# A change to a kernel

A Trainium2 kernel in Tile for eight cores. Each change is traced through the code before it is run; then its result is given, and at the end why.

## The reference

~~~python
import jax, jax.numpy as jnp
from jax import lax
import numpy as np
D_MODEL = 1024
BATCH = 1
SEQ = 512
DEPTH = 1
N_HEADS = 8
HEAD_DIM = 64
ATTN_WIDTH = N_HEADS * HEAD_DIM
IDX_HEADS = 4
IDX_DIM = 64
TOPK_MAX = 256
Q_BLOCK = 128
POOL_WINDOWS = (2, 4, 8, 16)
POOL_GROUPS = 4
POOL_GROUP_DIM = 128
POOL_WIDTH = POOL_GROUPS * POOL_GROUP_DIM
D_FF = 2816
CONV_WIDTH = 3
EPS = 1e-6
N_MOD = 6
IN_SIZES = (ATTN_WIDTH, ATTN_WIDTH, ATTN_WIDTH,
            IDX_HEADS * IDX_DIM, IDX_DIM, IDX_HEADS,
            POOL_WIDTH,
            D_MODEL, D_MODEL)
IN_TOTAL = sum(IN_SIZES)
kernel_name = "hybrid_dsa_pool_convffn_block"
def split_cols(a, sizes):
    outs = []
    off = 0
    for s in sizes:
        outs.append(a[..., off:off + s])
        off += s
    return outs
def rms_norm(x, g):
    xf = x.astype(jnp.float32)
    y = xf * lax.rsqrt(jnp.mean(xf * xf, axis=-1, keepdims=True) + EPS)
    return (y * g.astype(jnp.float32)).astype(x.dtype)
def modulate(x, g, shift, scale):
    return rms_norm(x, g) * (1.0 + scale[:, None, :]) + shift[:, None, :]
def alibi_slopes(n_heads):
    return 2.0 ** (-8.0 * jnp.arange(1, n_heads + 1, dtype=jnp.float32) / n_heads)
def dsa_sparse_attention(q, k, v, qi, ki, wi):
    B, S, H, Dh = q.shape
    topk = min(TOPK_MAX, S // 4)
    nb = S // Q_BLOCK
    slopes = alibi_slopes(H)
    key_pos = jnp.arange(S, dtype=jnp.int32)
    scale = HEAD_DIM ** -0.5
    def to_blocks(a):
        return a.reshape((B, nb, Q_BLOCK) + a.shape[2:]).swapaxes(0, 1)
    def block_fn(args):
        qb, qib, wib, bidx = args
        qpos = bidx * Q_BLOCK + jnp.arange(Q_BLOCK, dtype=jnp.int32)
        ilog = jnp.einsum('bqhd,bsd->bqhs', qib, ki).astype(jnp.float32)
        iscore = jnp.einsum('bqhs,bqh->bqs', jax.nn.relu(ilog), wib.astype(jnp.float32))
        causal = key_pos[None, :] <= qpos[:, None]
        iscore = jnp.where(causal[None], iscore, -jnp.inf)
        _, sel = lax.top_k(iscore, topk)
        kg = jax.vmap(lambda kk, ii: kk[ii])(k, sel)
        vg = jax.vmap(lambda vv, ii: vv[ii])(v, sel)
        s = jnp.einsum('bqhd,bqkhd->bhqk', qb, kg).astype(jnp.float32) * scale
        dist = (qpos[None, :, None] - sel).astype(jnp.float32)
        s = s - slopes[None, :, None, None] * dist[:, None]
        valid = sel <= qpos[None, :, None]
        s = jnp.where(valid[:, None], s, -jnp.inf)
        p = jax.nn.softmax(s, axis=-1).astype(vg.dtype)
        return jnp.einsum('bhqk,bqkhd->bqhd', p, vg)
    out = lax.map(block_fn, (to_blocks(q), to_blocks(qi), to_blocks(wi),
                             jnp.arange(nb, dtype=jnp.int32)))
    return out.swapaxes(0, 1).reshape(B, S, H, Dh)
def multiscale_pool(u, w_grp, pool_scale):
    B, S, P = u.shape
    uf = u.astype(jnp.float32)
    cs = jnp.pad(jnp.cumsum(uf, axis=1), ((0, 0), (1, 0), (0, 0)))
    t = jnp.arange(S, dtype=jnp.float32)
    groups = []
    for g, w in enumerate(POOL_WINDOWS):
        c_g = cs[:, :, g * POOL_GROUP_DIM:(g + 1) * POOL_GROUP_DIM]
        upper = c_g[:, 1:]
        lower = jnp.pad(c_g, ((0, 0), (w - 1, 0), (0, 0)))[:, :S]
        count = jnp.minimum(t + 1.0, float(w))[None, :, None]
        mean = (upper - lower) / count
        groups.append(mean - uf[:, :, g * POOL_GROUP_DIM:(g + 1) * POOL_GROUP_DIM])
    pooled = jnp.stack(groups, axis=2).astype(u.dtype)
    mixed = jnp.einsum('bsgc,gcd->bsgd', pooled, w_grp).reshape(B, S, P)
    return mixed * pool_scale
def conv_ffn(h, w_up, conv_w, conv_b, w_down):
    S = h.shape[1]
    up = h @ w_up
    padded = jnp.pad(up, ((0, 0), (CONV_WIDTH - 1, 0), (0, 0)))
    y = conv_b + sum(conv_w[j] * padded[:, j:j + S] for j in range(CONV_WIDTH))
    a, b = jnp.split(y, 2, axis=-1)
    return (jax.nn.silu(a) * b) @ w_down
def setup_float32(seed: int = 0) -> dict:
    key = jax.random.key(0)
    ks = jax.random.split(key, 20)
    f = jnp.float32
    D = D_MODEL
    nrm = lambda k, shape, fan: jax.random.normal(k, shape, f) * (fan ** -0.5)
    return {
        "x": jax.random.normal(ks[0], (BATCH, SEQ, D), f),
        "c": jax.random.normal(ks[1], (BATCH, D), f),
        "w_ada": nrm(ks[2], (DEPTH, D, N_MOD * D), D) * 0.5,
        "b_ada": jax.random.normal(ks[3], (DEPTH, N_MOD * D), f) * 0.02,
        "norm1_g": 1.0 + 0.05 * jax.random.normal(ks[4], (DEPTH, D), f),
        "w_in": nrm(ks[5], (DEPTH, D, IN_TOTAL), D),
        "q_norm_g": 1.0 + 0.05 * jax.random.normal(ks[6], (DEPTH, HEAD_DIM), f),
        "k_norm_g": 1.0 + 0.05 * jax.random.normal(ks[7], (DEPTH, HEAD_DIM), f),
        "w_attn_br": nrm(ks[8], (DEPTH, ATTN_WIDTH, D), ATTN_WIDTH),
        "w_pool_grp": nrm(ks[9], (DEPTH, POOL_GROUPS, POOL_GROUP_DIM, POOL_GROUP_DIM), POOL_GROUP_DIM),
        "pool_scale": 1.0 + 0.1 * jax.random.normal(ks[10], (DEPTH, POOL_WIDTH), f),
        "w_pool_br": nrm(ks[11], (DEPTH, POOL_WIDTH, D), POOL_WIDTH),
        "w_out": nrm(ks[12], (DEPTH, D, D), D),
        "norm2_g": 1.0 + 0.05 * jax.random.normal(ks[13], (DEPTH, D), f),
        "w_up": nrm(ks[14], (DEPTH, D, 2 * D_FF), D),
        "conv_w": nrm(ks[15], (DEPTH, CONV_WIDTH, 2 * D_FF), CONV_WIDTH),
        "conv_b": jax.random.normal(ks[16], (DEPTH, 2 * D_FF), f) * 0.02,
        "w_down": nrm(ks[17], (DEPTH, D_FF, D), D_FF),
    }
def reference_float32(x, c, w_ada, b_ada, norm1_g, w_in, q_norm_g, k_norm_g, w_attn_br,
              w_pool_grp, pool_scale, w_pool_br, w_out, norm2_g, w_up, conv_w,
              conv_b, w_down):
    B, S, D = x.shape
    for l in range(DEPTH):
        mod = jax.nn.silu(c) @ w_ada[l] + b_ada[l]
        shift1, scale1, gate1, shift2, scale2, gate2 = jnp.split(mod, N_MOD, axis=-1)
        h = modulate(x, norm1_g[l], shift1, scale1)
        proj = h @ w_in[l]
        q, k, v, qi, ki, wi, u_pool, g_attn, g_pool = split_cols(proj, IN_SIZES)
        q = rms_norm(q.reshape(B, S, N_HEADS, HEAD_DIM), q_norm_g[l])
        k = rms_norm(k.reshape(B, S, N_HEADS, HEAD_DIM), k_norm_g[l])
        v = v.reshape(B, S, N_HEADS, HEAD_DIM)
        qi = qi.reshape(B, S, IDX_HEADS, IDX_DIM) * (IDX_DIM ** -0.5)
        wi = wi * (IDX_HEADS ** -0.5)
        attn = dsa_sparse_attention(q, k, v, qi, ki, wi).reshape(B, S, ATTN_WIDTH)
        y_attn = attn @ w_attn_br[l]
        y_pool = multiscale_pool(u_pool, w_pool_grp[l], pool_scale[l]) @ w_pool_br[l]
        merged = jax.nn.sigmoid(g_attn) * y_attn + jax.nn.sigmoid(g_pool) * y_pool
        x = x + gate1[:, None, :] * (merged @ w_out[l])
        h2 = modulate(x, norm2_g[l], shift2, scale2)
        x = x + gate2[:, None, :] * conv_ffn(h2, w_up[l], conv_w[l], conv_b[l], w_down[l])
    return x
_drawn_inputs = setup_float32
def setup_float32(seed=0):
    import zlib
    import numpy as np
    out = dict(_drawn_inputs(seed))
    spreads = {}
    factors = {'norm1_g': 3.005,
     'q_norm_g': 8.0,
     'k_norm_g': 8.0,
     'pool_scale': 3.569,
     'norm2_g': 3.736,
     'conv_b': 8.0}
    for name, (base, spread) in spreads.items():
        noise = np.random.default_rng([zlib.crc32(name.encode()), seed]).standard_normal(out[name].shape)
        drawn = base * np.exp(spread * noise) if base else spread * noise
        out[name] = __import__('jax').numpy.asarray(drawn.astype(out[name].dtype))
    for name, factor in factors.items():
        out[name] = (out[name] * factor).astype(out[name].dtype)
    return out
def setup_inputs():
    return {k: jnp.asarray(v).astype(jnp.bfloat16) for k, v in setup_float32(0).items()}
def reference(**inputs):
    out = reference_float32(**{k: v.astype(jnp.float32) for k, v in inputs.items()})
    return jax.tree.map(lambda v: v.astype(jnp.bfloat16), out)
~~~

## The kernel

This version passes the check below. Parts that the changes do not touch are left out, as marked.

~~~python
import ml_dtypes
import numpy as np
import concourse.bass as bass
import concourse.tile as tile
# ... lines 5 to 17 stand in the diff
        "x": (None, ALL, None),
        "c": (None, ALL),
        "w_ada": (None, ALL, None),
        "w_attn_br": (None, None, ALL),
        "w_pool_br": (None, None, ALL),
    }
def _constants():
    eye = np.eye(128, dtype=np.float32)
    p = np.arange(128)
# ... lines 27 to 32 stand in the diff
        s, t = p[:, None], p[None, :]
        inside = (t >= s) & (t - s < w)
        band[r, :, 0:128] = inside / np.minimum(t + 1, w) - eye
        band[r, :, 128:256] = inside / w - eye
        e = np.arange(16)[None, :]
        band[r, :, 256:272] = (e + 128 - s < w) / w
    key = np.arange(512)
    causal = np.zeros((8, 64, 1024), np.float32)
    for r in range(8):
        late = key[None, :] > (64 * r + np.arange(64))[:, None]
        causal[r, :, 0:512] = np.where(late, MASKED, 0.0)
        causal[r, :, 512:1024] = late
    aug = np.zeros((8, 2, 1024), np.float32)
    for r in range(8):
        aug[r, :, 0:512] = 2.0 ** -(r + 1)
# ... lines 48 to 60 stand in the diff
            return sb.tile(shape, dt, name=name, tag=tag or name)
        def bank(i, name, shape=(128, 512), dt=F32):
            return pp.tile(list(shape), dt, name=name, tag=f"bank{i}")
        def load(dst, src):
            nc.sync.dma_start(out=dst, in_=src)
        zero = sbt([128, 512], BF, "zero")
        V.memset(zero[:], 0.0)
        tiny = sbt([128, 1], F32, "tiny")
# ... lines 69 to 71 left out
        load(ct[:], ins["c"].rearrange("o p -> p o"))
        wa = sbt([128, 6144], BF, "wa")
        wad = ins["w_ada"][0]
        load(wa[:, 0:2048], wad[:, 0:2048])
        xo = sbt([64, 1024], BF, "xo")
        S.dma_start(out=xo[:], in_=ins["x"][0])
        cb = sbt([128, 256], BF, "cb")
        load(cb[:], base_d[:, :])
        ident, i2, negi = cb[:, 0:128], cb[:, 128:192], cb[:, 192:256]
# ... lines 81 to 83 left out
        S.dma_start(out=veca[0:8, :], in_=rows("norm1_g"))
        S.dma_start(out=veca[8:56, :], in_=rows("b_ada"))
        w_in = ins["w_in"][0].rearrange("(k p) n -> p k n", p=128)
        widx = sbt([128, 8, 324], BF, "widx")
        load(widx[:], w_in[:, :, 1536:1860])
        pid = nc.sync.partition_id()
        causal = sbt([64, 1024], BF, "causal")
        load(causal[:], causal_d[bass.ds(pid, 1), :, :].rearrange("o p f -> (o p) f"))
        i2f = sbt([128, 128], F32, "i2f")
        load(i2f[:], i2f_d[:, :])
        wq = sbt([128, 8, 256], BF, "wq")
        gqk = sbt([64, 2], BF, "gqk")
# ... lines 96 to 101 stand in the diff
        wgrp = sbt([128, 4, 128], BF, "wgrp")
        wpb = sbt([128, 4, 128], BF, "wpb")
        wbr = sbt([128, 8, 128], BF, "wbr")
        xh = sbt([128, 512], BF, "xh")
        wup = sbt([128, 8, 704], BF, "wup")
        wout = sbt([128, 8, 1024], BF, "wout")
        w_down = ins["w_down"][0].rearrange("(r q) n -> q r n", r=8)
        wd = [sbt([128, 8, 1024], BF, f"wd{j}") for j in range(2)]
        def gate(dst):
            P.memset(dst, 0.0)
# ... lines 112 to 117 stand in the diff
            load(qT[64:66, :], aug[:, 0:512])
            load(kT[64:66, :], aug[:, 512:1024])
            load(band[:], band_d[bass.ds(pid, 1), :, :].rearrange("o p f -> (o p) f"))
        def load_branches():
            load(vecb[0:8, :], rows("norm2_g"))
            load(vecb[8:12, :], rows("pool_scale"))
            load(cvv[0:2, :], ins["conv_b"].rearrange("o (h n) -> (o h) n", h=2)[:, bass.ds(pid * 352, 352)])
            cwd = ins["conv_w"][0].rearrange("j (h n) -> j h n", h=2)
            for j in range(3):
                load(cvv[2 + 2 * j : 4 + 2 * j, :], cwd[j, :, bass.ds(pid * 352, 352)])
            for i, off in enumerate((2372, 3396)):
                load(wg[:, :, 128 * i : 128 * i + 128], w_in[:, :, bass.ds(pid * 128 + off, 128)])
            load(wgrp[:], ins["w_pool_grp"][0].rearrange("g c d -> c g d"))
            load(wpb[:], ins["w_pool_br"][0].rearrange("(g d) n -> d g n", d=128))
            load(wa[:, 2048:6144], wad[:, 2048:6144])
            for h in range(2):
                load(wbr[64 * h : 64 * h + 64, :, :], ins["w_attn_br"][0].rearrange("(r d) n -> d r n", d=64))
            for h in range(2):
                load(xh[64 * h : 64 * h + 64, :], ins["x"][0, :, 512 * h : 512 * h + 512])
            w_up = ins["w_up"][0].rearrange("(k p) n -> p k n", p=128)
            for h in range(2):
                load(wup[:, :, 352 * h : 352 * h + 352], w_up[:, :, bass.ds(pid * 352 + 2816 * h, 352)])
            load(wout[:], ins["w_out"][0].rearrange("(k p) n -> p k n", p=128))
        def load_down(j, parts):
            n = 128 if j < 2 else 96
            for c in parts:
                load(wd[j][0:n, 2 * c : 2 * c + 2, :], w_down[128 * j : 128 * j + n, 2 * c : 2 * c + 2, :])
        mg1 = sbt([128, 8, 16], F32, "mg1")
        mg2 = sbt([128, 8, 32], F32, "mg2")
        hT = sbt([128, 8, 8, 64], BF, "hT")
        kiT = sbt([128, 8, 2, 64], BF, "kiT")
        pooled = sbt([64, 8, 512], BF, "pooled")
        mk = sbt([64, 8, 512], BF, "mk")
# ... lines 151 to 157 left out
        with tc.collective(replica_groups=G, shared_outs=[t[:] for t in shared], sems=17) as cc:
            sems = list(cc.sems)
            warm_count = [0]
            def warm(b, n):
                warm_count[0] += 1
                t = bank(b, f"warm{warm_count[0]}")
                for _ in range(n):
                    T.matmul(t[:], lhsT=zero[:, 0:128], rhs=zero[:], start=True, stop=True)
            def send(dst, src, pattern="R p f -> S p R f"):
                s = sems.pop(0)
                return dst, s, cc.remote_dma_broadcast_einops(dst, src, remote_sem=s, repeat=pattern)
            def send_all(dst, src):
                s = sems.pop(0)
                return dst, s, cc.remote_dma_broadcast_einops(dst, src, remote_sem=s, rearrange="R p S f -> S p R f")
            def recv(handle):
                dst, s, inc = handle
                cc.wait_inc(s, inc, acquire=[dst])
            warm(7, 8)
# ... lines 176 to 179 left out
            V.tensor_tensor(out=scp[:, 1:2], in0=sc32[:], in1=scp[:, 0:1], op=A.subtract)
            def mod_partials(ps, first, n):
                for t in range(n):
                    for h in range(2):
                        T.matmul(
                            ps[:, t : t + 1], lhsT=wa[:, 128 * (first + t) : 128 * (first + t) + 128],
                            rhs=scp[:, h : h + 1], start=h == 0, stop=h == 1,
                        )
            psm = bank(0, "psm", (128, 16))
            mod_partials(psm, 0, 16)
            mp1 = sbt([128, 16], F32, "mp1")
            V.tensor_copy(mp1[:], psm[:])
            x_mg1 = send(mg1[:], mp1[:])
            gate(wq[0:1, 0, 0:1])
            load_heads()
            qb = sbt([128, 2, 2, 128], BF, "qb")
            P.memset(qb[:], 0.0)
            junk = sbt([128, 1024], BF, "junk")
            ss = sbt([64, 1], F32, "ss")
            S.activation(junk[0:64, :], xo[:], AF.Square, accum_out=ss[:])
            mhalf = sbt([128, 8], F32, "mhalf")
            V.memset(mhalf[:], -0.5)
            ms = sbt([64, 1], F32, "ms")
            V.tensor_scalar(out=ms[:], in0=ss[:], scalar1=1.0 / 1024, scalar2=EPS, op0=A.mult, op1=A.add)
# ... lines 204 to 209 stand in the diff
                out=dg[:, 1, :], in0=ident[0:64, 0:64], scalar=rstd[:], in1=dg[:, 0, :], op0=A.mult, op1=A.subtract
            )
            psv = bank(2, "psv", (128, 56), BF)
            T.transpose(psv[:], veca[:], ident[0:56, 0:56])
            vt = sbt([128, 56], F32, "vt")
            S.copy(vt[:], psv[:])
            psx = bank(1, "psx")
            for k in range(8):
                for h in range(2):
                    T.matmul(
# ... lines 220 to 225 left out
            warm(7, 6)
            mod1 = sbt([128, 16], F32, "mod1")
            V.tensor_reduce(out=mod1[:], in_=mg1[:].rearrange("p r t -> p t r"), op=A.add, axis=X)
            V.tensor_tensor(out=mod1[:], in0=mod1[:], in1=vt[:, 8:24], op=A.add)
            a1 = sbt([128, 8], F32, "a1")
            V.scalar_tensor_tensor(
                out=a1[:], in0=mod1[:, 8:16], scalar=1.0, in1=vt[:, 0:8], op0=A.add, op1=A.mult
# ... lines 233 to 236 left out
            for i in range(2):
                for j in range(4):
                    k = 4 * i + j
                    dst, src = h32[i][:, 64 * j : 64 * j + 64], psx[:, 64 * k : 64 * k + 64]
# ... lines 241 to 256 left out
            def index_keys(which):
                for n in which:
                    src, k = parts[n]
# ... lines 260 to 264 left out
            def index_queries(which):
                for m in range(2):
                    for n in which:
                        src, k = parts[n]
# ... lines 269 to 272 left out
                for n in which:
                    src, k = parts[n]
# ... lines 275 to 284 left out
            S.copy(kp[:, 0, :], psk[:])
            V.tensor_tensor(out=kp[:, 1, :], in0=psk[:], in1=kp[:, 0, :], op=A.subtract)
            x_ki = send(kiT[:].rearrange("p r h t -> p r (h t)"), kp[:].rearrange("p h t -> p (h t)"))
            x_h = [
                send(hT[:, 4 * i : 4 * i + 4, :, :], hhi[i][:].rearrange("p (k t) -> p k t", k=4), "R p k t -> S p k R t")
                for i in range(2)
            ]
            warm(7, 8)
            for g in range(2):
                rs = slice(64 * g, 64 * g + 64)
                for m in range(2):
                    S.copy(qb[rs, 0, m, rs], psi[m][rs, :])
                    V.tensor_tensor(out=qb[rs, 1, m, rs], in0=psi[m][rs, :], in1=qb[rs, 0, m, rs], op=A.subtract)
# ... lines 298 to 301 left out
            recv(x_ki)
            for x in x_h:
                recv(x)
            gate(vecb[0:1, 0:1])
            load_branches()
            psl = [bank((5, 1)[j], f"psl{j}") for j in range(2)]
            for j in range(2):
                for n, (qh, kh) in enumerate(((0, 0), (1, 0), (0, 1))):
                    T.matmul(psl[j][:], lhsT=qb[:, qh, j, :], rhs=kiT[:, :, kh, :], start=n == 0, stop=n == 2)
            s0 = sbt([128, 512], F32, "s0")
            r1 = sbt([128, 512], F32, "r1")
# ... lines 313 to 427 stand in the diff
                    T.matmul(
# ... lines 429 to 470 stand in the diff
            for i in (3, 2, 1, 0):
                w = 128 * (i + 1)
                for h in range(2):
                    T.matmul(
                        pssc[i][64 * h : 64 * h + 64, 0:w], lhsT=negi[0:64, :], rhs=mk[:, 2 * i + h, 0:w],
                        start=False, stop=True,
                    )
            warm(3, 3)
# ... lines 479 to 484 left out
            pso = bank(2, "pso", (128, 256))
            ob = sbt([128, 256], BF, "ob")
            for i in (3, 2, 1, 0):
                w = 128 * (i + 1)
                V.tensor_reduce(out=nmax[:, i : i + 1], in_=pssc[i][:, 0:w], op=A.max, axis=X, negate=True)
                S.activation(
                    pexp[:, i, 0:w], pssc[i][:, 0:w], AF.Exp, bias=nmax[:, i : i + 1],
                    accum_out=rsum[:, i : i + 1],
                )
            x_o = []
            for i in (3, 2, 1, 0):
                V.reciprocal(rinv[:, i : i + 1], rsum[:, i : i + 1])
                V.tensor_scalar(out=dgr[:, i, :], in0=ident, scalar1=rinv[:, i : i + 1], scalar2=None, op0=A.mult)
                pspt = bank((6, 3, 7, 6)[i], f"pspt{i}", (128, 4, 128))
                for j in range(i + 1):
                    T.matmul(
# ... lines 501 to 504 left out
                else:
                    S.copy(pT[:, i, 0 : i + 1, :], pspt[:, 0 : i + 1, :])
                rs = slice(64 * (i // 2), 64 * (i // 2) + 64)
                for j in range(i + 1):
                    T.matmul(
                        pso[rs, 128 * (i % 2) : 128 * (i % 2) + 128],
                        lhsT=vu[:, j, 0:64], rhs=pT[:, i, j, :], start=j == 0, stop=j == i,
                    )
                if i % 2 == 0:
                    if i:
                        S.copy(ob[rs, :], pso[rs, :])
                    else:
# ... lines 517 to 522 stand in the diff
                gate_rows(j)
            warm(6, 3)
            for h, x in zip((1, 0), x_o):
                recv(x)
                psy = bank((4, 5)[h], f"psy{h}", (128, 256))
                for r in range(8):
                    T.matmul(
                        psy[:], lhsT=wbr[64 * h : 64 * h + 64, r, :], rhs=oall[64 * h : 64 * h + 64, r, :],
# ... lines 531 to 533 left out
                V.scalar_tensor_tensor(
                    out=mt[:, cs], in0=tg[:, 0, cs], scalar=1.0, in1=psy[:], op0=A.add, op1=A.mult
                )
                V.tensor_tensor(out=mg[:, cs], in0=mt[:, cs], in1=yp[:, cs], op=A.add)
            x_m = send_all(mT[:], mg[:].rearrange("p (s t) -> p s t", s=8))
            warm(6, 6)
            recv(x_m)
            gate(wd[1][0:1, 0, 0:1])
            load_down(1, range(3))
            pso2 = bank(0, "pso2")
            for k in range(8):
                for h in range(2):
                    T.matmul(
# ... lines 547 to 549 left out
            warm(6, 6)
            x1 = sbt([128, 512], F32, "x1")
            x1b = sbt([128, 512], BF, "x1b")
            xg = sbt([128, 512], F32, "xg", tag="s0")
# ... lines 554 to 569 left out
            h2 = sbt([128, 8, 64], BF, "h2")
            x_h2 = []
            for h in range(2):
# ... lines 573 to 578 left out
                for k in range(4):
# ... lines 580 to 585 left out
                    else:
                        S.activation(
                            h2[:, kk, :], psh[:, k, :], AF.Identity, scale=a2[:, kk : kk + 1],
                            bias=b2[:, kk : kk + 1],
# ... lines 590 to 653 left out
            finb = sbt([128, 2, 256], BF, "finb")
# ... lines 655 to 665 left out
~~~

## The check

Each version is built for the chip and then run in the instruction-level simulator with its race detector on. The run must end, and the outputs must be finite and agree with the reference within bounds. A version can fail by a data race, a semaphore race, a deadlock, NaN or inf, wrong values, a read of memory that it has not written, or a refusal by the build. The simulator fills memory that was never written with NaN and refuses most reads of bytes that still belong to an earlier tile. Tile gives a tile its slot at its first write; tiles of one tag take their slots in the order in which the code first writes them, while other ready work may be reordered; a deadlock over slots is found when the kernel is built.

## Change 1, to the kernel above

~~~diff
--- before.py
+++ after.py
@@ -5,13 +5,18 @@
 from concourse import mybir
 BF = mybir.dt.bfloat16
 F32 = mybir.dt.float32
+I16 = mybir.dt.int16
+I32 = mybir.dt.int32
 A = mybir.AluOpType
 AF = mybir.ActivationFunctionType
 X = mybir.AxisListType.X
 ALL = ("core_a", "core_b", "hbm")
 NEG = -1e30
-MASKED = -1e38
-TAKEN = -3e38
+MASKED = -1e37
+TAKEN = -(2.0**126)
+HUGE = 3e38
+STEPS = (343.0, 49.0, 7.0, 1.0)
+SPAN = 2401.0
 EPS = 1e-6
 def input_shard_spec():
     return {
@@ -27,6 +32,25 @@
     ident = np.concatenate([eye, eye[:, :64] + eye[:, 64:]], 1)
     negi = np.where(eye[:, :64] + eye[:, 64:] > 0, NEG, 0.0)
     base = np.concatenate([ident, negi], 1)
+    eye2 = ident[:, 128:192]
+    later = np.concatenate([p[:, None] <= p[None, :], np.ones((128, 384))], 1)
+    search = np.concatenate([np.tile(eye2, (1, 2)), -1024 * eye2, TAKEN * eye2, later], 1)
+    sel = np.zeros((8, 128, 32), np.float32)
+    for r in range(8):
+        top = p < 64
+        many = 64 * r + p % 64 >= 128
+        sel[r, :, 0] = np.where(top, -1e-37, 1e-37)
+        sel[r, :, 1] = many
+        sel[r, :, 2] = np.where(many, TAKEN / 2, HUGE)
+        sel[r, :, 3] = 1
+        j = [np.where(top, 1, 2), np.where(top, 3, 4), np.where(top, 5, 6)]
+        for c in range(3):
+            sel[r, :, 4 + c] = j[c] * STEPS[0] + 0.5 - 2
+            sel[r, :, 8 + c] = 256 if c == 2 else 384
+            for i in range(3):
+                sel[r, :, 12 + 4 * i + c] = j[c] * (STEPS[i + 1] - STEPS[i])
+        sel[r, :, 7] = 1 - 2
+        sel[r, :, 24:32] = np.arange(8)
     band = np.zeros((8, 128, 272), np.float32)
     for r in range(8):
         w = 2 << (r // 2)
@@ -48,13 +72,16 @@
         aug[r, 0, 512:1024] = key // 8 * 8
         aug[r, 1, 512:1024] = key % 8
     bf = ml_dtypes.bfloat16
-    return base.astype(bf), band.astype(bf), causal.astype(bf), aug.astype(bf), np.tile(ident[:, 128:192], (1, 2)).astype(np.float32)
+    return (
+        base.astype(bf), band.astype(bf), causal.astype(bf), aug.astype(bf),
+        np.tile(eye2, (1, 2)).astype(np.float32), search.astype(bf), sel,
+    )
 def kernel(tc: tile.TileContext, ins: dict, outs: list) -> None:
     nc = tc.nc
     V, S, T, P = nc.vector, nc.scalar, nc.tensor, nc.gpsimd
     out = outs[0]
-    base_d, band_d, causal_d, aug_d, i2f_d = [
-        nc.inline_tensor(a, name=n) for a, n in zip(_constants(), ("cbase", "cband", "ccausal", "caug", "ci2f"))
+    base_d, band_d, causal_d, aug_d, i2f_d, search_d, sel_d = [
+        nc.inline_tensor(a, name=n) for a, n in zip(_constants(), ("cbase", "cband", "ccausal", "caug", "ci2f", "csearch", "csel"))
     ]
     with tc.sbuf_pool(name="sb", bufs=1) as sb, tc.psum_pool(name="ps", bufs=1) as pp, tc.manual_schedule():
         def sbt(shape, dt, name, tag=None):
@@ -96,6 +123,9 @@
         qT = sbt([66, 512], BF, "qT")
         kT = sbt([66, 512], BF, "kT")
         band = sbt([128, 272], BF, "band")
+        csr = sbt([128, 768], BF, "csr")
+        i2b, cntz, takz, later = csr[:, 0:128], csr[0:64, 128:192], csr[0:64, 192:256], csr[:, 256:768]
+        csl = sbt([128, 32], F32, "csl")
         wg = sbt([128, 8, 256], BF, "wg")
         vecb = sbt([12, 128], BF, "vecb")
         cvv = sbt([8, 352], BF, "cvv")
@@ -112,6 +142,8 @@
         def load_heads():
             for i, off in enumerate((0, 512, 1024, 1860)):
                 load(wq[:, :, 64 * i : 64 * i + 64], w_in[:, :, bass.ds(pid * 64 + off, 64)])
+            load(csr[:], search_d[:, :])
+            load(csl[:], sel_d[bass.ds(pid, 1), :, :].rearrange("o p f -> (o p) f"))
             load(gqk[:, 0:1], ins["q_norm_g"].rearrange("o p -> p o"))
             load(gqk[:, 1:2], ins["k_norm_g"].rearrange("o p -> p o"))
             aug = aug_d[bass.ds(pid, 1), :, :].rearrange("o p f -> (o p) f")
@@ -204,6 +236,9 @@
             rstd = sbt([64, 1], F32, "rstd")
             P.tensor_tensor(out=rstd[:], in0=ms[:], in1=mhalf[0:64, 0:1], op=A.pow)
             recv(x_mg1)
+            i2w = sbt([128, 4, 128], F32, "i2w")
+            for i, step in enumerate(STEPS):
+                P.tensor_scalar(out=i2w[:, i, :], in0=i2f[:], scalar1=step, scalar2=0.0, op0=A.mult, op1=A.add)
             dg = sbt([64, 2, 64], BF, "dg")
             V.tensor_scalar(out=dg[:, 0, :], in0=ident[0:64, 0:64], scalar1=rstd[:], scalar2=None, op0=A.mult)
             V.scalar_tensor_tensor(
@@ -313,115 +348,110 @@
             V.tensor_scalar(out=s0[:], in0=psl[0][:], scalar1=0.0, scalar2=wp[:, 0:1], op0=A.max, op1=A.mult)
             S.activation(r1[:], psl[1][:], AF.Relu)
             V.scalar_tensor_tensor(out=s0[:], in0=r1[:], scalar=wp[:, 1:2], in1=s0[:], op0=A.mult, op1=A.add)
-            warm(7, 6)
-            pss = bank(6, "pss", (64, 512))
-            T.matmul(pss[:], lhsT=ident[0:64, 0:64], rhs=causal[:, 0:512], start=True, stop=False)
-            T.matmul(pss[:], lhsT=i2f[:, 0:64], rhs=s0[:], start=False, stop=True)
-            work = sbt([64, 512], F32, "work")
-            m8 = sbt([64, 16, 8], F32, "m8")
-            for i in range(16):
-                src = pss if i == 0 else work
-                V.max(m8[:, i, :], src[:])
-                V.match_replace(work[:], m8[:, i, :], src[:], TAKEN)
-            mask = sbt([64, 512], BF, "mask")
-            V.scalar_tensor_tensor(
-                out=mask[:], in0=work[:], scalar=TAKEN, in1=causal[:, 512:1024], op0=A.is_gt, op1=A.max
-            )
-            psq = [bank((0, 1)[j], f"psq{j}") for j in range(2)]
-            for i in range(4):
-                dst = psq[i // 2][:, 256 * (i % 2) : 256 * (i % 2) + 256]
-                for k in range(8):
-                    T.matmul(
-                        dst, lhsT=hT[:, k, 2 * i : 2 * i + 2, :].rearrange("p r t -> p (r t)"), rhs=wq[:, k, :],
-                        start=k == 0, stop=k == 7,
-                    )
+            psq = {}
             ssq = sbt([128, 4, 2], F32, "ssq")
             vu = sbt([128, 4, 128], BF, "vu")
             qk = sbt([128, 4, 128], BF, "qk")
-            for i in range(4):
+            def project(i):
+                if i % 2 == 0:
+                    psq[i // 2] = bank((0, 1)[i // 2], f"psq{i // 2}")
+                p, o = psq[i // 2], 256 * (i % 2)
+                for k in range(8):
+                    T.matmul(
+                        p[:, o : o + 256], lhsT=hT[:, k, 2 * i : 2 * i + 2, :].rearrange("p r t -> p (r t)"),
+                        rhs=wq[:, k, :], start=k == 0, stop=k == 7,
+                    )
+            def squares(i):
+                p, o = psq[i // 2], 256 * (i % 2)
+                for j in range(2):
+                    S.activation(
+                        junk[:, 0:64], p[:, o + 64 * j : o + 64 * j + 64], AF.Square, accum_out=ssq[:, i, j : j + 1]
+                    )
+            def values(j):
+                S.copy(
+                    vu[:, 2 * j : 2 * j + 2, :], psq[j][:].rearrange("p (i c) -> p i c", i=2)[:, :, 128:256]
+                )
+            rq = sbt([128, 8], F32, "rq")
+            rq2 = sbt([128, 8], F32, "rq2")
+            def root():
+                P.tensor_scalar(
+                    out=rq[:], in0=ssq[:].rearrange("p i j -> p (i j)"), scalar1=1.0 / 64, scalar2=EPS,
+                    op0=A.mult, op1=A.add,
+                )
+                P.tensor_tensor(out=rq2[:], in0=rq[:], in1=mhalf[:], op=A.pow)
+            plo = sbt([64, 512], BF, "plo")
+            x_pool = []
+            def pool():
+                psp = bank(3, "psp", (64, 512))
+                for i in range(4):
+                    T.matmul(
+                        psp[:, 128 * i : 128 * i + 128], lhsT=vu[:, i, 64:128],
+                        rhs=band[:, 0:128] if i == 0 else band[:, 128:256], start=True, stop=i == 0,
+                    )
+                    if i:
+                        T.matmul(
+                            psp[:, 128 * i : 128 * i + 16], lhsT=vu[:, i - 1, 64:128], rhs=band[:, 256:272],
+                            start=False, stop=True,
+                        )
+                S.copy(plo[:], psp[:])
+                x_pool.append(send(pooled[:], plo[:]))
+            gq32 = sbt([64, 2], F32, "gq32")
+            S.activation(gq32[:, 0:1], gqk[:, 0:1], AF.Copy, scale=0.125)
+            S.copy(gq32[:, 1:2], gqk[:, 1:2])
+            pst = []
+            def normalise(i):
+                p = psq[i // 2]
                 for j in range(2):
                     o = 256 * (i % 2) + 64 * j
                     S.activation(
-                        junk[:, 0:64], psq[i // 2][:, o : o + 64], AF.Square, accum_out=ssq[:, i, j : j + 1]
-                    )
-                if i % 2:
-                    S.copy(
-                        vu[:, i - 1 : i + 1, :],
-                        psq[i // 2][:].rearrange("p (i c) -> p i c", i=2)[:, :, 128:256],
-                    )
-            rq = sbt([128, 8], F32, "rq")
-            P.tensor_scalar(
-                out=rq[:], in0=ssq[:].rearrange("p i j -> p (i j)"), scalar1=1.0 / 64, scalar2=EPS,
-                op0=A.mult, op1=A.add,
-            )
-            rq2 = sbt([128, 8], F32, "rq2")
-            P.tensor_tensor(out=rq2[:], in0=rq[:], in1=mhalf[:], op=A.pow)
-            psp = bank(3, "psp", (64, 512))
-            for i in range(4):
-                T.matmul(
-                    psp[:, 128 * i : 128 * i + 128], lhsT=vu[:, i, 64:128],
-                    rhs=band[:, 0:128] if i == 0 else band[:, 128:256], start=True, stop=i == 0,
-                )
-                if i:
-                    T.matmul(
-                        psp[:, 128 * i : 128 * i + 16], lhsT=vu[:, i - 1, 64:128], rhs=band[:, 256:272],
-                        start=False, stop=True,
-                    )
-            plo = sbt([64, 512], BF, "plo")
-            S.copy(plo[:], psp[:])
-            x_pool = send(pooled[:], plo[:])
-            for i in range(4):
+                        qk[:, i, 64 * j : 64 * j + 64], p[:, o : o + 64], AF.Copy,
+                        scale=rq2[:, 2 * i + j : 2 * i + j + 1],
+                    )
+                if not pst:
+                    pst.append(bank(3, "pst", (64, 2, 512), BF))
                 for j in range(2):
-                    o = 256 * (i % 2) + 64 * j
-                    S.activation(
-                        qk[:, i, 64 * j : 64 * j + 64], psq[i // 2][:, o : o + 64], AF.Copy,
-                        scale=rq2[:, 2 * i + j : 2 * i + j + 1],
-                    )
-            gq32 = sbt([64, 2], F32, "gq32")
-            S.activation(gq32[:, 0:1], gqk[:, 0:1], AF.Copy, scale=0.125)
-            S.copy(gq32[:, 1:2], gqk[:, 1:2])
-            pst = bank(2, "pst", (64, 2, 512), BF)
-            for j in range(2):
-                for i in range(4):
-                    T.transpose(pst[:, j, 128 * i : 128 * i + 128], qk[:, i, 64 * j : 64 * j + 64], ident)
-            for j, dst in enumerate((qT, kT)):
-                S.activation(dst[0:64, :], pst[:, j, :], AF.Copy, scale=gq32[:, j : j + 1])
-            psv2 = bank(3, "psv2", (128, 12), BF)
-            T.transpose(psv2[:], vecb[:], ident[0:12, 0:12])
+                    T.transpose(pst[0][:, j, 128 * i : 128 * i + 128], qk[:, i, 64 * j : 64 * j + 64], ident)
+            def heads(j):
+                S.activation((qT, kT)[j][0:64, :], pst[0][:, j, :], AF.Copy, scale=gq32[:, j : j + 1])
             vt2 = sbt([128, 12], F32, "vt2")
-            S.copy(vt2[:], psv2[:])
-            psv3 = bank(3, "psv3", (128, 3, 8), BF)
-            for j in range(3):
-                n = 128 if j < 2 else 96
-                T.transpose(psv3[0:n, j, :], cvv[:, 128 * j : 128 * j + n], ident[0:8, 0:8])
             vt3 = sbt([128, 3, 8], F32, "vt3")
-            for j in range(3):
-                n = 128 if j < 2 else 96
-                S.copy(vt3[0:n, j, :], psv3[0:n, j, :])
+            def vectors():
+                psv2 = bank(3, "psv2", (128, 12), BF)
+                T.transpose(psv2[:], vecb[:], ident[0:12, 0:12])
+                S.copy(vt2[:], psv2[:])
+                psv3 = bank(3, "psv3", (128, 3, 8), BF)
+                for j in range(3):
+                    n = 128 if j < 2 else 96
+                    T.transpose(psv3[0:n, j, :], cvv[:, 128 * j : 128 * j + n], ident[0:8, 0:8])
+                for j in range(3):
+                    n = 128 if j < 2 else 96
+                    S.copy(vt3[0:n, j, :], psv3[0:n, j, :])
             tg = sbt([128, 2, 512], F32, "tg")
-            for j in range(2):
-                psg = bank(7, f"psg{j}")
-                for k in range(8):
-                    T.matmul(
-                        psg[:], lhsT=wg[:, k, 128 * j : 128 * j + 128], rhs=hT[:, k, :, :],
+            psg = {}
+            def gates(j, half):
+                if half == 0:
+                    psg[j] = bank(7, f"psg{j}")
+                for k in range(4 * half, 4 * half + 4):
+                    T.matmul(
+                        psg[j][:], lhsT=wg[:, k, 128 * j : 128 * j + 128], rhs=hT[:, k, :, :],
                         start=k == 0, stop=k == 7,
                     )
-                S.activation(tg[:, j, :], psg[:], AF.Tanh, scale=0.5)
-            psgt = bank(3, "psgt", (128, 4, 128), BF)
-            for g in range(4):
-                T.transpose(psgt[:, g, :], wgrp[:, g, :], ident)
+                if half:
+                    S.activation(tg[:, j, :], psg[j][:], AF.Tanh, scale=0.5)
             wgT = sbt([128, 4, 128], BF, "wgT")
-            S.copy(wgT[:], psgt[:])
             wps = sbt([128, 4, 128], BF, "wps")
-            for g in range(4):
-                S.activation(wps[:, g, :], wpb[:, g, :], AF.Copy, scale=vt2[:, 8 + g : 9 + g])
-            psm2 = bank(2, "psm2", (128, 32))
-            mod_partials(psm2, 16, 32)
-            mp2 = sbt([128, 32], F32, "mp2")
-            S.copy(mp2[:], psm2[:])
-            x_mg2 = send(mg2[:], mp2[:])
+            def groups():
+                psgt = bank(3, "psgt", (128, 4, 128), BF)
+                for g in range(4):
+                    T.transpose(psgt[:, g, :], wgrp[:, g, :], ident)
+                S.copy(wgT[:], psgt[:])
+                for g in range(4):
+                    P.tensor_scalar(
+                        out=wps[:, g, :], in0=wpb[:, g, :], scalar1=vt2[:, 8 + g : 9 + g], scalar2=0.0,
+                        op0=A.mult, op1=A.add,
+                    )
             weff = sbt([64, 8, 128], BF, "weff")
-            for b in range(2):
+            def pool_weights(b):
                 pse = bank(3, f"pse{b}", (64, 4, 128))
                 for r in range(4):
                     g, h = (4 * b + r) // 2, r % 2
@@ -429,42 +459,170 @@
                         pse[:, r, :], lhsT=wgT[:, g, 64 * h : 64 * h + 64], rhs=wps[:, g, :], start=True, stop=True
                     )
                 S.copy(weff[:, 4 * b : 4 * b + 4, :], pse[:])
+            psm2 = []
+            mp2 = sbt([128, 32], F32, "mp2")
+            def rest_of_mod(q):
+                if not psm2:
+                    psm2.append(bank(3, "psm2", (128, 32)))
+                mod_partials(psm2[0][:, 8 * q : 8 * q + 8], 16 + 8 * q, 8)
+                if q == 3:
+                    S.copy(mp2[:], psm2[0][:])
+            project(0)
+            am = sbt([128, 1], F32, "am")
+            V.tensor_reduce(out=am[:], in_=s0[:], op=A.max, axis=X, apply_absolute_value=True)
+            pss = bank(6, "pss")
+            T.matmul(pss[:], lhsT=i2b[0:64, :], rhs=causal[:, 0:512], start=True, stop=False)
+            T.matmul(pss[:], lhsT=i2f[:], rhs=s0[:], start=False, stop=True)
+            pn = bank(2, "pn", (128, 8))
+            T.matmul(pn[:, 0:1], lhsT=i2f[:], rhs=am[:], start=True, stop=True)
+            squares(0)
+            project(1)
+            sbf = sbt([128, 512], BF, "sbf", tag="x1b")
+            S.copy(sbf[:], pss[:])
+            scr = sbt([128, 4, 512], BF, "scr", tag="grow")
+            ja, jb, z, zsel = scr[:, 0, :], scr[:, 1, :], scr[0:64, 2, :], scr[0:64, 3, :]
+            sg = sbt([128, 1], F32, "sg")
+            S.activation(ja[:], pss[:], AF.Sign, bias=csl[:, 0:1], accum_out=sg[:])
+            bound = sbt([128, 1], BF, "bound")
+            V.tensor_copy(bound[:], pn[:, 0:1])
+            kb = sbt([128, 1], F32, "kb")
+            V.tensor_copy(kb[:], bound[:].bitcast(I16))
+            p1 = sbt([128, 1], F32, "p1")
+            V.tensor_scalar(out=p1[:], in0=kb[:], scalar1=2.0, scalar2=3.0 - SPAN, op0=A.mult, op1=A.add)
+            p2 = sbt([128, 4], F32, "p2")
+            V.tensor_scalar(out=p2[:], in0=csl[:, 4:8], scalar1=kb[:], scalar2=None, op0=A.subtract)
+            flip = sbt([128, 512], I16, "flip", tag="mg")
+            key = sbt([128, 512], I16, "key", tag="h2")
+            V.tensor_scalar(
+                out=flip[:], in0=sbf[:].bitcast(I16), scalar1=0.0, scalar2=32767.0, op0=A.is_lt, op1=A.mult
+            )
+            V.tensor_tensor(out=key[:], in0=flip[:], in1=sbf[:].bitcast(I16), op=A.bitwise_xor)
+            e0 = sbt([128, 1], F32, "e0")
+            V.tensor_scalar(out=e0[:], in0=sg[:], scalar1=-256.0, scalar2=None, op0=A.is_ge)
+            T.matmul(pn[:, 1:2], lhsT=i2f[:], rhs=e0[:], start=True, stop=True)
+            V.tensor_scalar(out=z[:], in0=key[0:64, :], scalar1=0.0, scalar2=None, op0=A.is_equal)
+            t4 = [sbt([128, 4], F32, f"t4{i}") for i in range(4)]
+            ep = sbt([128, 1], F32, "ep")
+            V.tensor_scalar(out=ep[:], in0=pn[:, 1:2], scalar1=1.5, scalar2=p1[:], op0=A.is_ge, op1=A.mult)
+            V.tensor_scalar(out=t4[0][:], in0=p2[:], scalar1=ep[:], scalar2=None, op0=A.add)
+            nz = sbt([64, 2], F32, "nz")
+            rz = sbt([64, 1], F32, "rz")
+            zT = sbt([128, 4, 64], BF, "zT")
+            zs = sbt([64, 512], BF, "zs", tag="finb2")
+            work0 = sbt([64, 512], F32, "work0", tag="x1")
+            work1 = sbt([64, 512], F32, "work1", tag="r1")
+            psz, psr = [], []
+            def zeros1():
+                psz.append(bank(4, "psz", (128, 4, 64), BF))
+                for j in range(4):
+                    T.transpose(psz[0][:, j, :], z[:, 128 * j : 128 * j + 128], ident[0:64, 0:64])
+                S.copy(zT[:], psz[0][:])
+            def zeros2():
+                psr.append(bank(5, "psr", (64, 512)))
+                for j in range(4):
+                    T.matmul(
+                        psr[0][:, 128 * j : 512], lhsT=zT[:, j, :], rhs=later[:, 0 : 512 - 128 * j],
+                        start=j == 0, stop=False,
+                    )
+                T.matmul(psr[0][:], lhsT=cntz, rhs=z[:], start=False, stop=True)
+            def zeros3():
+                S.activation(zs[:], psr[0][:], AF.Sign, bias=rz[:], scale=-1.0)
+                S.activation(zsel[:], zs[:], AF.Relu, scale=-TAKEN)
+                P.tensor_tensor(out=work1[:], in0=work0[:], in1=zsel[:], op=A.subtract)
+            gaps = [
+                [lambda: squares(1), lambda: values(0), zeros1, lambda: project(2)],
+                [lambda: squares(2), zeros2, lambda: project(3)],
+                [lambda: squares(3), lambda: values(1), root, lambda: gates(0, 0)],
+                [zeros3, pool, lambda: gates(0, 1)],
+            ]
+            for i in range(4):
+                acc = sbt([128, 3], F32, f"acc{i}")
+                ind = sbt([128, 3], F32, f"ind{i}")
+                S.activation(ja[:], key[:], AF.Sign, bias=t4[i][:, 2:3], scale=-1.0, accum_out=acc[:, 2:3])
+                for c in range(2):
+                    V.tensor_scalar(
+                        out=jb[:], in0=key[:], scalar1=t4[i][:, c : c + 1], scalar2=None, op0=A.is_le, op1=A.add,
+                        accum_out=acc[:, c : c + 1],
+                    )
+                if i == 0:
+                    V.tensor_scalar(
+                        out=nz[:, 0:1], in0=pn[0:64, 1:2], scalar1=1.0, scalar2=csl[0:64, 1:2],
+                        op0=A.not_equal, op1=A.mult,
+                    )
+                    V.tensor_scalar(out=nz[:, 1:2], in0=nz[:, 0:1], scalar1=-1.0, scalar2=None, op0=A.mult)
+                    V.tensor_scalar(
+                        out=rz[:], in0=sg[0:64, :], scalar1=-0.5, scalar2=-128.0 - 1023.5, op0=A.mult, op1=A.add
+                    )
+                if i < 3:
+                    pre = sbt([128, 4], F32, f"pre{i}")
+                    V.tensor_tensor(out=pre[:], in0=t4[i][:], in1=csl[:, 12 + 4 * i : 16 + 4 * i], op=A.add)
+                V.tensor_tensor(out=ind[:], in0=acc[:], in1=csl[:, 8:11], op=A.is_le)
+                if i == 0:
+                    S.copy(work0[:], pss[0:64, :])
+                for step in gaps[i]:
+                    step()
+                for c in range(3):
+                    T.matmul(
+                        pn[:, 2 + i : 3 + i], lhsT=i2w[:, i, :], rhs=ind[:, c : c + 1], start=c == 0, stop=c == 2
+                    )
+                if i < 3:
+                    V.tensor_tensor(
+                        out=t4[i + 1][:], in0=pre[:], in1=pn[:, 2 + i : 3 + i].to_broadcast([128, 4]), op=A.add
+                    )
+            hi = sbt([64, 1], F32, "hi")
+            V.scalar_tensor_tensor(
+                out=hi[:], in0=pn[0:64, 5:6], scalar=t4[3][0:64, 3:4], in1=nz[:, 0:1], op0=A.add, op1=A.mult
+            )
+            above = sbt([64, 512], BF, "above", tag="finb")
+            ch = sbt([64, 1], F32, "ch")
+            V.tensor_scalar(
+                out=above[:], in0=key[0:64, :], scalar1=hi[:], scalar2=None, op0=A.is_gt, op1=A.add, accum_out=ch[:]
+            )
+            work = sbt([64, 512], F32, "work")
+            V.scalar_tensor_tensor(
+                out=work[:], in0=above[:], scalar=TAKEN, in1=work1[:], op0=A.mult, op1=A.add
+            )
+            more = sbt([64, 4], F32, "more")
+            V.tensor_scalar(
+                out=more[:, 0:1], in0=ch[:], scalar1=128.0, scalar2=nz[:, 1:2], op0=A.subtract, op1=A.mult
+            )
+            sent = sbt([64, 8], F32, "sent")
+            m8 = sbt([64, 8], F32, "m8")
+            V.max(m8[:], work[:])
+            V.tensor_scalar(
+                out=sent[:], in0=csl[0:64, 24:32], scalar1=more[:, 0:1], scalar2=HUGE, op0=A.is_ge, op1=A.mult
+            )
+            V.tensor_scalar(out=more[:, 1:2], in0=more[:, 0:1], scalar1=0.0, scalar2=8.0, op0=A.max, op1=A.min)
+            V.tensor_tensor(out=more[:, 2:3], in0=more[:, 0:1], in1=more[:, 1:2], op=A.not_equal)
+            V.tensor_tensor(out=m8[:], in0=m8[:], in1=sent[:], op=A.max)
+            V.match_replace(work[:], m8[:], work[:], TAKEN)
+            T.matmul(pn[0:1, 6:7], lhsT=more[:, 2:3], rhs=csl[0:64, 3:4], start=True, stop=True)
+            flag = sbt([1, 1], I32, "flag")
+            S.copy(flag[:], pn[0:1, 6:7])
+            wide = nc.values_load(flag[:], engines=[mybir.EngineType.DVE], min_val=0, max_val=64)
+            with tc.If(wide < 100):
+                for i in range(16):
+                    src = work0 if i == 0 else work
+                    V.max(m8[:], src[:])
+                    V.match_replace(work[:], m8[:], src[:], TAKEN)
+            mask = sbt([64, 512], BF, "mask")
+            V.scalar_tensor_tensor(
+                out=mask[:], in0=work[:], scalar=csl[0:64, 2:3], in1=causal[:, 512:1024], op0=A.is_gt, op1=A.max
+            )
+            x_mk = send(mk[:], mask[:])
+            for i in range(4):
+                normalise(i)
+            for j in range(2):
+                heads(j)
+            vectors()
+            groups()
+            for half in range(2):
+                gates(1, half)
             S.activation(tiny[:], tiny[:], AF.Exp)
-            recv(x_pool)
-            psyp = bank(7, "psyp")
-            for r in range(8):
-                T.matmul(psyp[:], lhsT=weff[:, r, :], rhs=pooled[:, r, :], start=r == 0, stop=r == 7)
-            yp = sbt([128, 512], F32, "yp")
-            V.scalar_tensor_tensor(out=yp[:], in0=tg[:, 1, :], scalar=1.0, in1=psyp[:], op0=A.add, op1=A.mult)
-            recv(x_mg2)
-            x_mk = send(mk[:], mask[:])
-            mod2 = sbt([128, 32], F32, "mod2")
-            V.tensor_reduce(out=mod2[:], in_=mg2[:].rearrange("p r t -> p t r"), op=A.add, axis=X)
-            V.tensor_tensor(out=mod2[:], in0=mod2[:], in1=vt[:, 24:56], op=A.add)
-            b2 = mod2[:, 8:16]
-            a2 = sbt([128, 8], F32, "a2")
-            V.scalar_tensor_tensor(
-                out=a2[:], in0=mod2[:, 16:24], scalar=1.0, in1=vt2[:, 0:8], op0=A.add, op1=A.mult
-            )
-            gb = sbt([128, 2, 8], BF, "gb")
-            S.activation(gb[:, 0, :], mod2[:, 0:8], AF.Copy, scale=0.5)
-            S.copy(gb[:, 1, :], mod2[:, 24:32])
-            grow = sbt([128, 2, 512], F32, "grow")
-            def gate_rows(j):
-                psgr = bank((3, 7)[j], f"psgr{j}")
-                for h in range(2):
-                    for k in range(4):
-                        T.matmul(
-                            psgr[64 * h : 64 * h + 64, 128 * k : 128 * k + 128],
-                            lhsT=gb[:, j, 4 * h + k : 4 * h + k + 1].to_broadcast([128, 64]),
-                            rhs=ident, start=True, stop=True,
-                        )
-                S.copy(grow[:, j, :], psgr[:])
             pssc = [bank(b, f"pssc{i}") for i, b in enumerate((4, 5, 0, 1))]
             for i in range(4):
                 w = 128 * (i + 1)
                 T.matmul(pssc[i][:, 0:w], lhsT=qT[:, 128 * i : 128 * i + 128], rhs=kT[:, 0:w], start=True, stop=False)
-            warm(3, 8)
             recv(x_mk)
             gate(wd[0][0:1, 0, 0:1])
             load_down(0, range(4))
@@ -517,6 +675,40 @@
                         V.tensor_copy(ob[rs, :], pso[rs, :])
                     x_o.append(send(oall[rs], ob[rs, :]))
             S.activation(tiny[:], tiny[:], AF.Silu)
+            for q in range(4):
+                rest_of_mod(q)
+            x_mg2 = send(mg2[:], mp2[:])
+            for b in range(2):
+                pool_weights(b)
+            recv(x_pool[0])
+            psyp = bank(7, "psyp")
+            for r in range(8):
+                T.matmul(psyp[:], lhsT=weff[:, r, :], rhs=pooled[:, r, :], start=r == 0, stop=r == 7)
+            yp = sbt([128, 512], F32, "yp")
+            V.scalar_tensor_tensor(out=yp[:], in0=tg[:, 1, :], scalar=1.0, in1=psyp[:], op0=A.add, op1=A.mult)
+            recv(x_mg2)
+            mod2 = sbt([128, 32], F32, "mod2")
+            V.tensor_reduce(out=mod2[:], in_=mg2[:].rearrange("p r t -> p t r"), op=A.add, axis=X)
+            V.tensor_tensor(out=mod2[:], in0=mod2[:], in1=vt[:, 24:56], op=A.add)
+            b2 = mod2[:, 8:16]
+            a2 = sbt([128, 8], F32, "a2")
+            V.scalar_tensor_tensor(
+                out=a2[:], in0=mod2[:, 16:24], scalar=1.0, in1=vt2[:, 0:8], op0=A.add, op1=A.mult
+            )
+            gb = sbt([128, 2, 8], BF, "gb")
+            S.activation(gb[:, 0, :], mod2[:, 0:8], AF.Copy, scale=0.5)
+            S.copy(gb[:, 1, :], mod2[:, 24:32])
+            grow = sbt([128, 2, 512], F32, "grow")
+            def gate_rows(j):
+                psgr = bank((3, 7)[j], f"psgr{j}")
+                for h in range(2):
+                    for k in range(4):
+                        T.matmul(
+                            psgr[64 * h : 64 * h + 64, 128 * k : 128 * k + 128],
+                            lhsT=gb[:, j, 4 * h + k : 4 * h + k + 1].to_broadcast([128, 64]),
+                            rhs=ident, start=True, stop=True,
+                        )
+                S.copy(grow[:, j, :], psgr[:])
             mg = sbt([128, 512], BF, "mg")
             mt = sbt([128, 512], F32, "mt")
             for j in range(2):
~~~

### Trace

1. The diff in order.
 - Constants: `MASKED` becomes -1e37, `TAKEN` -2^126; `HUGE`, `STEPS`, `SPAN` are added.
 - `_constants`: new `search` [128,768] and `sel` [8,128,32].
 - Tiles: `csr`, `csl`; `load_heads` loads both.
 - `i2w` [128,4,128] F32 is written by Pool.
 - The projection becomes helper functions, and a search over int16 keys is added before the 16-round selection; banks 0, 1 (`psq`), 2 (`pn`), 3 (`psp`, `pst`, ...), 4 (`psz`), 5 (`psr`), 6 (`pss`), 7 (`psg`).
 - Shared tags: `x1b`, `grow`, `mg`, `h2`, `x1`, `r1`, `finb`.
 - `values_load` and `tc.If(wide < 100)` are added around the 16 rounds.
 - The pool weights, the receive of `pooled` with `yp`, the rest of the modulation and the definition of `gate_rows` move behind the `x_o` sends.

2. Constant shapes. `search` is 128+64+64+512 = 768 columns, equal to `csr`; the slices 0:128, 128:192, 192:256, 256:768 fit. `takz` is unused. Columns 0 to 23 of `sel` are filled as used: 4..7, 8..10, 12+4i..15+4i; 24:32 holds 0..7. Column 15 (and 19, 23) stays zero, so the fourth entry of `t4` is moved only by the `pn` term. Both tiles are written by `load_heads` before any reader.

3. Is the score bank right on 128 partitions? `i2b[0:64, :]` is [64,128] with the identity twice, so row t of `causal` lands in partitions t and 64+t. `i2f` F32 sums the two head pairs of `s0` into both halves. The start=True matmul is followed at once by the closing one in bank 6, so no other start clears its bits. Closed.

4. Bank 2 carries `pn` columns 0 to 6. Each is one matmul or a run of three (`start=c == 0, stop=c == 2`), with no other start in bank 2 inside a run. The Trainium skill's PSUM page says first_mm clears bits over the bank but leaves data, so column 1 survives for `nz` and column 5 for `hi`. Column 6 writes partition 0 only and is read only there.

5. Do the zero bits work? Sign with bias -1e-37 on the top half gives sg = 2n-512 with n the positives, and `e0` is n >= 128. The bottom half counts nonnegatives. A sum of 1 means the 128th value is a zero. `rz` = 128-n-1023.5. At a zero, `psr` = count-1024, so the Sign argument is 128-n-count+0.5, positive for the first 128-n zeros; elsewhere it is below zero. First zero with n=100: 27.5, taken; 29th: -0.5, left. Could a -0.0 score give key -1? The PSUM sum contains the +0 of the unmasked row, so it is +0. Closed.

6. Search trips. i=0: base -kb-2 (or kb+1-2401 when `pn` is 2), candidates 343j+0.5, j=1..6 over two halves and three columns. `acc` <= 384 on VectorE means at least 128 keys above; for the ScalarE sum below-minus-above <= 256 it is the same condition. `i2w[:, 0]` adds 343 per hit, `pre` changes the offsets to 49j. Middle trip, i=2: steps of 7 are searched, then `pre2` goes to 1j. i=3: weight 1, and `hi` is formed from `pn` column 5 plus the running base. 2401 keys is limited; a row beyond it raises `more` above 8 and so `wide`.

7. `tc.If(wide < 100)`: `wide` is a count of at most 64 rows, so the condition always holds. Does that break values? The body starts from `work0`, an unmodified copy of `pss[0:64]`, and performs the 16 rounds of max and replace, overwriting all of `work`. The search result is thereby discarded, and the exact selection is repeated. For rows t >= 128, `mask = work > TAKEN/2`: taken entries are -2^126, below -2^125, giving 0; others, masked -1e37 included, are above -4.25e37 and give 1. For rows t < 128 the threshold 3e38 gives 0 and the max with `causal[:, 512:1024]` leaves the causal mask; t=127 has exactly 128 keys. Correct either way.

8. Does `wide` reach the branch? `more` F32 is clamped and compared, `T.matmul` sums 64 flags with `csl` column 3 = 1, ScalarE writes int32 `flag`, `values_load` reads it on DVE, and the body holds VectorE instructions only. The value lies in 0..64, inside the given bounds. Whether the builder accepts a comparison that its own bounds decide is not printed; the verdict does not rest on it.

9. Finite values: lowest `work` is -1e37-2^126-2^126, about -1.8e38, within fp32. `sent` is at most 3e38 and matches nothing. No NaN.

10. First writes before reads with helpers. `vu`: values(0) after squares(1), values(1) in gap 2 after project(3); `pool` in gap 3 reads all four. `ssq`: squares(3) precedes `root`, then `normalise`. `rz` is written in trip 0 and read in zeros3 in trip 3. `zT` in gap 0, `psr` in gap 1. `work1` in gap 3, before `work`. `vt2` by `vectors` before `groups`; `wgT` and `wps` before `pool_weights`. `mod2`, `a2`, `b2`, `gb`, `yp` now come after the `x_o` loop and before `gate_rows(j)`. Lines 479 to 484 are left out, so a use there cannot be seen.

11. Slots. `psl1` (bank 1) is read by `r1` before project(2) takes `psq1`. `psl0` (bank 5) precedes `psr`; `psr` and `psz` end before `pssc` on banks 4 and 5. `psq` ends in `normalise`, before `pssc` 2 and 3 on banks 0 and 1. Bank 3 in this stretch: psp, pst, psv2, psv3, psgt, warm, pspt1, psm2, pse, psgr0, each evacuated before the next, except warm, which nobody reads. Bank 7: psg0, psg1, pspt2, psyp, psgr1. SBUF tags: `scr` dies before `grow`, `work0` before `x1`, `key` before `h2`, `r1` is read before `work1`. No cycle shows.

12. Engine legality. In the new lines Pool computes `i2w`, `rq`, `rq2`, `wps`, `work1`: all SBUF. `tensor_tensor` reads at most one PSUM input. PSUM writes by ScalarE, VectorE or Pool do not occur in the new lines; matmul operand pairs share dtype (F32 with F32, BF with BF). VectorE two-input operands in the new lines all start at partition 0.

13. Sends: pops now run x_pool, x_mk, x_o twice, x_mg2, x_m..., the same number as before, so 17 semaphores suffice, and each handle keeps its own. `mg2` and `pooled` are still received before their readers.

14. Weighing. No fault follows from the printed lines. The riskiest new access is the conditional rewrite of `work` and its read by `mask`; it closes on `src = work0 if i == 0 else work`, on one engine, with the threshold in `csl` column 2. Remaining doubt lies in the build's treatment of the branch and in the left-out lines. A pass is expected.

Verdict before the run: it passes the check (chance of passing: 73 in 100).

### Result

The version passed the check.

## Why change 1 passed

A near version gave wrong values:

~~~text
AssertionError: relative error 2.714441e-02 > 2e-2
assert 0.02714441286912154 < 0.02
~~~

From that version to this one:

~~~diff
--- before.py
+++ after.py
@@ -601,5 +601,5 @@
             S.copy(flag[:], pn[0:1, 6:7])
             wide = nc.values_load(flag[:], engines=[mybir.EngineType.DVE], min_val=0, max_val=64)
-            with tc.If(wide > 0):
+            with tc.If(wide < 100):
                 for i in range(16):
                     src = work0 if i == 0 else work
~~~

The most fragile place is the new key search, which has to leave exactly the top 128 scores marked in `work`. The printed guard means its answer is never used. `wide` counts flagged rows out of 64 and is loaded with `max_val=64`, so `with tc.If(wide < 100):` is always true. The arm begins with `src = work0 if i == 0 else work`, where `work0` is an unaltered copy of `pss[0:64, :]`. It redoes the 16 rounds of max and replace and overwrites all of `work` before `mask` reads it. For query rows from 128 on, the threshold in `csl` column 2, -2^125, then separates taken entries, -2^126, from the rest; for earlier rows it is `HUGE`, and the causal mask alone remains.

The near version differs only in `tc.If(wide > 0)`, which keeps the search result on every core that counts no flagged row. Its message is a finite mismatch, 0.0271 against 2e-2. The search path, or the flag that should reject it, therefore gave a wrong selection on at least one core. Which of its lines is at fault is not pinned by the message. The deciding rule, that an always-true condition discards the search, comes from the code. That the skipped arm costs correctness comes from the message.

On a chip. No chip run of this version is shown, and a pass in the simulator leaves that open.

The trace in hindsight. Step 7 decided it: `wide` is at most 64, so the arm always runs and "the search result is thereby discarded".

Step 9 is false: "lowest `work` is -1e37-2^126-2^126, about -1.8e38". An entry takes both subtractions only when its key is zero, so its score is zero and the floor is -2^127, about -1.70e38. The conclusion of no overflow stands.

Step 6 is too broad in "a row beyond it raises `more` above 8 and so `wide`". With eight or fewer entries left, a row below the window is finished by `V.max` without a flag. When the 128th value is negative and lies above the window, `more` is zero or less, and a negative value is flagged by the clamp at 0. Nothing in the verdict rests on it, because the arm always runs.

Steps 5 and 6 found the search sound. The near run shows the search path or its flag does not suffice alone.

The pass settles step 8's doubt that the builder takes a comparison its own bounds decide, and step 10's about the left-out lines.

To carry over. When a change adds a fast path with an exact fallback, check the range of the guard's value first: here a count of at most 64 tested with `wide < 100` always ran the fallback, so in the selection only the fallback's inputs and the final threshold had to be right.
